# A change to a kernel

A Trainium2 kernel in raw Bass. Each change is traced through the code before it is run; then its result is given, and at the end why.

## The inputs

From the reference program:

~~~python
D_MODEL = 2048
BATCH = 1
SEQ = 256
DEPTH = 1
HEAD_DIM = 128
N_FOX_HEADS = 8
N_MOBA_HEADS = 8
FOX_WIDTH = N_FOX_HEADS * HEAD_DIM
MOBA_WIDTH = N_MOBA_HEADS * HEAD_DIM
MIX_WIDTH = FOX_WIDTH + MOBA_WIDTH
FOX_Q_BLOCK = 128
MOBA_BLOCK = 256
MOBA_TOPK = 3
MOBA_Q_CHUNK = 32
REL_BUCKETS = 32
REL_MAX_DIST = 128
N_GROUPS = 4
EXPERTS_PER_GROUP = 4
N_EXPERTS = N_GROUPS * EXPERTS_PER_GROUP
EXPERT_TOPK = 2
D_EXPERT = 512
EPS = 1e-6
NEG = -1e30
kernel_name = 'hymba_fox_moba_hmoe_layer'
_drawn_inputs = setup_inputs
def setup_inputs(seed: int = 0) -> dict:
    key = jax.random.key(seed)
    ks = jax.random.split(key, 20)
    f32 = jnp.float32
    L = DEPTH
    nrm = jax.random.normal
    x = nrm(ks[0], (BATCH, SEQ, D_MODEL), f32)
    attn_norm_g = 1.0 + 0.02 * nrm(ks[1], (L, D_MODEL), f32)
    w_qkv = nrm(ks[2], (L, D_MODEL, 3 * MIX_WIDTH), f32) * D_MODEL ** -0.5
    w_fg = nrm(ks[3], (L, D_MODEL, N_FOX_HEADS), f32) * (0.1 * D_MODEL ** -0.5)
    w_in = jnp.concatenate([w_qkv, w_fg], axis=-1)
    b_forget = 4.0 + 0.5 * nrm(ks[4], (L, N_FOX_HEADS), f32)
    fox_out_norm_g = 1.0 + 0.02 * nrm(ks[5], (L, FOX_WIDTH), f32)
    moba_out_norm_g = 1.0 + 0.02 * nrm(ks[6], (L, MOBA_WIDTH), f32)
    rel_bias = 0.5 * nrm(ks[7], (N_MOBA_HEADS, REL_BUCKETS), f32)
    w_out = nrm(ks[8], (L, MIX_WIDTH, D_MODEL), f32) * MIX_WIDTH ** -0.5
    ffn_norm_g = 1.0 + 0.02 * nrm(ks[9], (L, D_MODEL), f32)
    w_group_router = nrm(ks[10], (L, D_MODEL, N_GROUPS), f32) * D_MODEL ** -0.5
    b_group_router = 0.01 * nrm(ks[11], (L, N_GROUPS), f32)
    w_expert_router = nrm(ks[12], (L, D_MODEL, N_GROUPS, EXPERTS_PER_GROUP), f32) * D_MODEL ** -0.5
    b_expert_router = 0.01 * nrm(ks[13], (L, N_GROUPS, EXPERTS_PER_GROUP), f32)
    w_gate = nrm(ks[14], (L, N_EXPERTS, D_MODEL, D_EXPERT), f32) * D_MODEL ** -0.5
    w_up = nrm(ks[15], (L, N_EXPERTS, D_MODEL, D_EXPERT), f32) * D_MODEL ** -0.5
    w_down = nrm(ks[16], (L, N_EXPERTS, D_EXPERT, D_MODEL), f32) * D_EXPERT ** -0.5
    final_norm_g = 1.0 + 0.02 * nrm(ks[17], (D_MODEL,), f32)
    return {'x': x, 'attn_norm_g': attn_norm_g, 'w_in': w_in, 'b_forget': b_forget,
            'fox_out_norm_g': fox_out_norm_g, 'moba_out_norm_g': moba_out_norm_g, 'rel_bias': rel_bias,
            'w_out': w_out, 'ffn_norm_g': ffn_norm_g, 'w_group_router': w_group_router,
            'b_group_router': b_group_router, 'w_expert_router': w_expert_router,
            'b_expert_router': b_expert_router, 'w_gate': w_gate, 'w_up': w_up, 'w_down': w_down,
            'final_norm_g': final_norm_g}
def setup_inputs(seed=0):
    import zlib
    import numpy as np
    out = dict(_drawn_inputs(seed))
    spreads = {}
    factors = {'fox_out_norm_g': 11.647,
     'moba_out_norm_g': 11.44,
     'b_group_router': 27.175,
     'b_expert_router': 62.211,
     'final_norm_g': 7.968,
     'ffn_norm_g': 8.0}
    for name, (base, spread) in spreads.items():
        noise = np.random.default_rng([zlib.crc32(name.encode()), seed]).standard_normal(out[name].shape)
        drawn = base * np.exp(spread * noise) if base else spread * noise
        out[name] = jnp.asarray(drawn.astype(out[name].dtype))
    for name, factor in factors.items():
        out[name] = (out[name] * factor).astype(out[name].dtype)
    return out
~~~

## The kernel

This version passes the check below. Parts that the changes do not touch are left out, as marked.

~~~python
from contextlib import ExitStack
import numpy as np
import concourse.bass as bass
from concourse import mybir
ALU = mybir.AluOpType
ACT = mybir.ActivationFunctionType
AX = mybir.AxisListType
F32 = mybir.dt.float32
F32R = mybir.dt.float32r
I32 = mybir.dt.int32
P = 128
T = 256
HALF = T // P
D = 2048
KD = D // P
HD = 128
HEADS = 16
FOX = 8
GROUP_H = 4
HEAD_GROUPS = HEADS // GROUP_H
NE = 16
F = 512
KF = F // P
CAP = 64
PAIRS = NE // 2
# ... lines 26 to 28 left out
NEG = -1e30
BUCKETS = 32
SCALE = HD ** -0.5
# ... lines 32 to 40 stand in the diff
SLOTS_PAIR = 2 * (2 * KD // KPS + KF * D // SLOT)
SLOTS_PASS = PAIRS * SLOTS_PAIR
N_HALVES = 2 * (SLOTS_IN + SLOTS_OUT)
SPLITS = 4
HALF_SLOT = SLOT // 2
assert SLOTS_QKV % RING == 0 and 2 * SLOTS_PAIR % MOE_RING == 0
COLS, C_N = {}, 0
for _name, _n in (("gT", 3 * KD), ("relT", HEADS), ("onehot", 384), ("ident", P), ("tri", P), ("ones", P),
                  ("strict", P), ("window", CAP), ("ramp", 4), ("steps", 4), ("wf", KD * FOX + 24),
                  ("wr", KD * (NG + NE) + 12), ("bf", HALF * FOX), ("rb", HALF * (NG + NE)), ("add4", NG + NE)):
# ... lines 51 to 54 left out
def small_table(i):
# ... lines 56 to 70 left out
    put("gT", gains.reshape(3 * KD, P).T)
    put("wf", i["w_in"][0, :, 3 * D:].reshape(KD, P, FOX).transpose(1, 0, 2))
    routers = np.concatenate([i["w_group_router"][0], i["w_expert_router"][0].reshape(D, NE)], 1)
    put("wr", routers.reshape(KD, P, NG + NE).transpose(1, 0, 2))
# ... lines 75 to 91 left out
def layer(nc, x_in, xT_in, small_in, w_in, w_out, w_gate, w_up, w_down, g_final, out):
    ctx = ExitStack()
    with ctx:
        def sem(name):
            return ctx.enter_context(nc.semaphore(name))
# ... lines 97 to 109 left out
        extra = sb("extra", [P, 4, SLOT])
        gfin = sb("gfin", [P, D])
        sg = sb("sg", [P, F])
        hid = sb("hid", [P, F])
        hidT = sb("hidT", [P, KF, P])
        pickD = sb("pickD", [P, HALF, 2 * CAP])
        pickW = sb("pickW", [P, HALF, 2 * CAP])
        y_sum = sb("y_sum", [P, HALF, D])
        early_a = sb("early_a", [P, 4, SLOT])
# ... lines 119 to 126 left out
        early_b = sb("early_b", [P, 2, SLOT])
        ring = sb("ring", [P, RING, SLOT])
# ... lines 129 to 134 left out
        xeT = heads[:, :].rearrange("p (k s) -> p k s", k=KD)
# ... lines 136 to 138 left out
        y_slots = rows[:, :]
        small = sb("small", [P, C_N])
        def of(name, rows_=P):
# ... lines 142 to 144 left out
        window, ramp, gT = of("window"), of("ramp"), of("gT")
# ... lines 146 to 151 left out
        pickWT = sb("pickWT", [P, T])
# ... lines 153 to 173 left out
        bank = [ctx.enter_context(nc.psum_tensor(f"bank{i}", [P, 512], F32)) for i in range(8)]
        xT_in_s = [sem(f"xT_loaded{c}") for c in range(4)]
        x_loaded, gfin_loaded = sem("x_loaded"), sem("gfin_loaded")
        first_half_in = sem("first_half_in")
        parts_ready = sem("parts_ready")
        parts_moved = sem("parts_moved")
        first_loaded, small_loaded = sem("first_loaded"), sem("small_loaded")
        slot_in = [sem(f"slot_in{s}") for s in range(RING)]
# ... lines 182 to 187 stand in the diff
        band_stored, c_stored, bias_loaded = sem("band_stored"), sem("c_stored"), sem("bias_loaded")
        bias_ready = sem("bias_ready")
        squares = sem("squares")
# ... lines 191 to 205 left out
        routed_pe, pass_ready = sem("routed_pe"), sem("pass_ready")
        y_begun = sem("y_begun")
        pickD_ready, pickW_ready = sem("pickD_ready"), sem("pickW_ready")
# ... lines 209 to 215 stand in the diff
        out_ready, out_stored = sem("out_ready"), sem("out_stored")
        window_ready = sem("window_ready")
        dve_step, act_step = sem("dve_step"), sem("act_step")
# ... lines 219 to 224 left out
        gT_cols = COLS["gT"].start
        OUT_ORDER = [(kind, cb, 2 * kind + j) for kind in range(2) for cb in range(4) for j in range(2)]
        GATHER_BANKS = (6, 7, 4, 5)
        LAST_BANKS = (0, 1, 6, 7)
# ... lines 229 to 240 stand in the diff
            def __init__(self, eng, own):
                self.eng, self.own, self.n = eng, own, 0
            def __call__(self, ins):
# ... lines 244 to 246 left out
        def half_block(n):
            s, part = divmod(n, 2)
            return s, s % RING, slice(part * HALF_SLOT, (part + 1) * HALF_SLOT)
        @block.sync
        def _(sp):
            def qkv_load(hg, s, first):
                b, j = divmod(s, KD // KPS)
                kind, half = divmod(hg, 2) if first else (hg // 2, hg % 2)
                col = kind * 3072 + half * 512 + b * 1024
                if not first or s >= RING:
                    sp.wait_ge(halves_split, 2 * (hg * SLOTS_QKV + s - RING + 1))
                sp.dma_start(ring[:, s % RING, :].rearrange("p (k n) -> p k n", k=KPS),
                             w_in_v[:, j, :, bass.ds(col, 512)]).then_inc(slot_in[s % RING], 16)
            sp.dma_start(small[:, 0:FIRST_COLS], small_in[:, 0:FIRST_COLS]).then_inc(first_loaded, 16)
            def xT_load(c):
                sp.dma_start(xT[:, 4 * c:4 * c + 4, :], xT_in[:, 4 * c:4 * c + 4, :]).then_inc(xT_in_s[c], 16)
            xT_load(0)
            for part, landed in enumerate((first_half_in, slot_in[0])):
                sp.dma_start(ring[:, 0, part * HALF_SLOT:(part + 1) * HALF_SLOT].rearrange("p (k n) -> p k n", k=2),
                             w_in_v[:, 0, 2 * part:2 * part + 2, 0:512]).then_inc(landed, 16)
# ... lines 267 to 271 left out
            sp.dma_start(small[:, FIRST_COLS:], small_in[:, FIRST_COLS:]).then_inc(small_loaded, 16)
            for s in range(3, SLOTS_QKV):
                qkv_load(0, s, True)
                if s == 4:
                    for h in range(HALF):
                        sp.dma_start(x[:, h, :], x_in[0, h * P:(h + 1) * P, :]).then_inc(x_loaded, 16)
# ... lines 278 to 294 stand in the diff
                sp.dma_start(ring[:, n % RING, :].rearrange("p (k n) -> p k n", k=KPS),
                             w_out_v[:, j, :, cb * 512:(cb + 1) * 512]).then_inc(slot_in[n % RING], 16)
# ... lines 297 to 317 stand in the diff
            sp.wait_ge(pass_ready, 1)
            passes = sp.value_load(n_pass[0:1, 0:1], min_val=1, max_val=T // CAP)
            with sp.If(passes > 1):
                with sp.Fori(1, passes) as p:
                    with sp.Fori(0, PAIRS // 2) as body:
                        body_loads(body, p * SLOTS_PASS + body * (2 * SLOTS_PAIR))
            for n in range(4):
                h, cols = n // 2, slice(n % 2 * (D // 2), (n % 2 + 1) * (D // 2))
                sp.wait_ge(out_ready, n + 1)
                sp.dma_start(out[0, h * P:(h + 1) * P, cols], x[:, h, cols]).then_inc(out_stored, 16)
            sp.wait_ge(out_stored, 16 * 4)
        @block.scalar
        def _(act):
            own = Own(act, act_step)
            for s in (exps_ready, gate_read, y_moved_act, t_moved):
                act.sem_inc(s, FREE)
# ... lines 334 to 336 left out
            def high(h, n):
# ... lines 338 to 341 left out
                else:
                    act.wait_ge(slot_in[at], 16 * (SLOTS_QKV // RING * h + s // RING + 1))
                if not (isinstance(h, int) and done < SPLITS):
                    act.wait_ge(halves_used, done - SPLITS + 1)
                nc.scalar.activation(w_hi[:, n % SPLITS, :], ring[:, at, cols], ACT.Copy).then_inc(halves_hi, 1)
            act.wait_ge(first_loaded, 16)
            for k in range(KD):
                if k % 4 == 0:
                    act.wait_ge(xT_in_s[k // 4], 16)
                nc.scalar.activation(hT_hi[:, k, :], xT[:, k, :], ACT.Copy,
                                     scale=gT[:, k:k + 1]).then_inc(hT_hi_ready, 1)
# ... lines 353 to 355 left out
            def attend(h, s):
                g = h - 1
                def turned(a):
                    act.wait_ge(t_full, FREE + 4 * g + a + 1)
                    act.wait_ge(pv_full, FREE + 4 * g + a)
                    nc.scalar.activation(prT[:, :], bank[7][:, 0:3 * P], ACT.Copy).then_inc(t_moved, 1)
                def exps(a):
                    act.wait_ge(nmx_ready, 4 * g + a + 1)
                    act.wait_ge(t_full, FREE + 4 * g + a)
# ... lines 365 to 368 left out
                def outputs(a):
                    n = 4 * g + a
                    act.wait_ge(pv_full, FREE + n + 1)
                    act.wait_ge(sq_added, 1 + n)
                    src = bank[4 + a % 2][:, 0:T]
                    nc.scalar.activation(oT_hi[:, bass.ds(n, 1), :].rearrange("p o t -> p (o t)"), src, ACT.Copy,
                                         scale=small[:, bass.ds(gT_cols + KD + n, 1)])
                    nc.scalar.activation(sq[:, :], src, ACT.Square).then_inc(o_hi_ready, 1)
# ... lines 377 to 382 left out
            def period(h, s, attending):
# ... lines 384 to 387 left out
                if s == SLOTS_QKV - 1:
                    act.wait_ge(halves_used, 2 * SLOTS_QKV * h + 2 * s + 2)
                    if attending:
                        act.wait_ge(pv_full, FREE + 4 * h)
# ... lines 392 to 408 left out
            with act.Fori(1, HEAD_GROUPS) as h:
# ... lines 410 to 418 left out
            def new_xT(cb):
                act.wait_ge(xt_full, 2 * cb + 1)
                nc.scalar.activation(newT[:, 4 * cb:4 * cb + 2, :], tokens_of(bank[XT_BANK[cb]][:, :]),
                                     ACT.Copy).then_inc(xt_moved_act, 1)
            for i in range(SLOTS_OUT):
                if i in (12, 14):
                    new_xT(i // 2 - 6)
                if 2 * i + 4 < 2 * SLOTS_OUT:
# ... lines 427 to 429 left out
                if 2 * i + 5 < 2 * SLOTS_OUT:
# ... lines 431 to 438 left out
            new_x(3)
            new_xT(3)
            root(4)
# ... lines 442 to 470 stand in the diff
                                     accum_out=ssq[:, 12 + n:13 + n]).then_inc(squares, 1)
                if n == 5:
                    root(5, slice(0, 1))
            root(6, slice(1, 2))
        @block.gpsimd
        def _(pool):
# ... lines 477 to 480 left out
            for w, n, gains in ((wf, FOX, gT[:, 0:KD]), (wr, NG + NE, gT[:, 2 * KD:3 * KD])):
                by_block = w[:, 0:KD * n].rearrange("p (k n) -> p k n", k=KD)
                nc.gpsimd.tensor_tensor(by_block, by_block, gains.unsqueeze(2).to_broadcast([P, KD, n]),
                                        ALU.mult).then_inc(wsmall_ready, 1)
# ... lines 485 to 494 left out
            def group_bias(g):
                pool.wait_ge(bias_loaded, 32 * (g + 1))
                if g:
                    pool.wait_ge(s_moved, FREE + 4 * g)
# ... lines 499 to 508 left out
            for n in range(HEADS):
                pool.wait_ge(o_hi_ready, n + 1)
                pool.wait_ge(sq_added, 1 + n)
                dst = sqs[:, n // FOX, :]
# ... lines 513 to 526 stand in the diff
                    beside()
                dve.wait_ge(ms_ready, k)
                dve.wait_ge(sd_ready, k + (k > 4))
                guess, error = r0[:, cols], r1[:, cols]
                own(nc.vector.reciprocal(guess, sd[:, cols]))
                own(nc.vector.tensor_tensor(error, guess, guess, ALU.mult))
                own(nc.vector.tensor_tensor(error, error, ms[:, cols], ALU.mult))
                own(nc.vector.tensor_scalar(error, error, -0.5, 1.5, ALU.mult, ALU.add))
                own(nc.vector.tensor_tensor(rs[:, k - 1 if row is None else row, cols], guess, error, ALU.mult))
            def low(h, n):
# ... lines 537 to 539 left out
                ins = nc.vector.tensor_tensor(w_lo[:, n % SPLITS, :], ring[:, at, cols],
                                              w_hi[:, n % SPLITS, :].bitcast(F32), ALU.subtract)
                ins.then_inc(halves_split, 1)
            dve.wait_ge(small_pe, 1)
            nc.vector.tensor_copy(band, bank[7][0:HEADS, 0:384]).then_inc(small_dve, 1)
            for k in range(KD):
                dve.wait_ge(hT_hi_ready, k + 1)
                nc.vector.scalar_tensor_tensor(out=hT_lo[:, k, :], in0=xT[:, k, :], scalar=gT[:, k:k + 1],
                                               in1=hT_hi[:, k, :].bitcast(F32), op0=ALU.mult,
# ... lines 549 to 552 left out
            def attend(h, s, part):
                g = h - 1
                def scores(a):
# ... lines 556 to 558 left out
                    dve.wait_ge(exps_ready, FREE + 4 * g + a)
# ... lines 560 to 564 left out
                    dve.wait_ge(s_moved, FREE + 4 * g + a + 1)
# ... lines 566 to 568 left out
                def probs(a):
                    dve.wait_ge(exps_ready, FREE + 4 * g + a + 1)
                    nc.vector.reciprocal(rinv[:, :], rsum[:, :]).then_inc(pr_ready, 1)
                    dve.wait_ge(pr_ready, FREE + 2 * (4 * g + a) + 1)
# ... lines 573 to 589 left out
            def by_head(h, s, dst, first_bank, scale, moved):
                dve.wait_ge(halves_used, 2 * SLOTS_QKV * h + 2 * s)
                for n in range(2):
                    nc.vector.tensor_tensor(dst[:, 2 * n:2 * n + 2, :], tokens_of(bank[first_bank + n][:, :]),
                                            scale[:, :].unsqueeze(1).to_broadcast([P, 2, T]),
                                            ALU.mult).then_inc(moved, 1)
# ... lines 596 to 649 left out
            def add_out(kind, cb):
                i = OUT_ORDER.index((kind, cb, 2 * kind + 1))
                dve.wait_ge(halves_used, 2 * (SLOTS_IN + i + 1))
# ... lines 653 to 662 left out
            for i in range(SLOTS_OUT):
# ... lines 664 to 675 left out
                if i in (1, 8):
                    dve.wait_ge(sums_full, 1 + i // 8)
                    rsqrt(2 + i // 8, bank[5 if i == 1 else 7][:, 256:258], D // 2)
                    dve.sem_inc(sums_read, 1)
# ... lines 680 to 701 left out
            best1, best2, first = rt[:, :, 40:44], rt[:, :, 44:48], rt[:, :, 48:52]
# ... lines 703 to 709 left out
            dve.wait_ge(parts_ready, 1)
            nc.vector.tensor_copy(hid[:, 0:T], bank[4][:, 0:T]).then_inc(parts_moved, 1)
# ... lines 712 to 722 left out
            for h in range(HALF):
                last = nc.vector.scalar_tensor_tensor(
                    out=rt[:, h, 100:116], in0=rt[:, h, 68:84], scalar=NEG, in1=rt[:, h, 4:20], op0=ALU.mult,
# ... lines 726 to 729 left out
            step(TT(hit, hit, ramp44, ALU.mult))
            step(TR(first, hit, AX.X, ALU.max))
            step(TT(hot2, hit, per_group(first), ALU.is_equal))
            step(TT(hot1, hot1, hot2, ALU.add))
            TT(wide_mask, hot1, per_group(g_hot), ALU.mult).then_inc(small_dve, 1)
# ... lines 735 to 739 left out
            step(TT(exp_e, exp_e, per_group(e_sum), ALU.mult))
            step(TT(exp_e, exp_e, hot1, ALU.mult))
# ... lines 742 to 744 left out
            own(nc.vector.scalar_tensor_tensor(out=pos[:, :, 0:NE], in0=ranks, scalar=1.0, in1=mask[:, :, :],
                                               op0=ALU.add, op1=ALU.mult))
# ... lines 747 to 750 left out
            def pick(dst, pair, ready):
                for half in range(HALF):
                    for e in range(2):
                        n = 2 * pair + e
                        n = slice(n, n + 1) if isinstance(n, int) else bass.ds(n, 1)
                        weight = rs[:, 3, half:half + 1] if dst is pickD else comb[:, half, n]
                        last = nc.vector.tensor_scalar(dst[:, half, e * CAP:(e + 1) * CAP], window, pos[:, half, n],
                                                       weight, ALU.is_equal, ALU.mult)
                last.then_inc(ready, 1)
            pick(pickD, 0, pickD_ready)
            step(TR(e_sum, exp_e, AX.X, ALU.add))
            step(nc.vector.reciprocal(e_sum, e_sum))
            step(TT(e_sum, e_sum, g_hot, ALU.mult))
            step(TT(e_sum, e_sum, per_half(g_sum), ALU.mult))
            step(TT(weight, exp_e, per_group(e_sum), ALU.mult),
                 nc.vector.tensor_scalar(pos[:, :, NE:], pos[:, :, 0:2], -float(CAP), None, ALU.add))
# ... lines 767 to 806 stand in the diff
                dve.wait_ge(squares, HALF + 8 + 4 * (h + 1))
                own(nc.vector.tensor_reduce(ssq[:, 20 + h:21 + h], ssq[:, 12 + 4 * h:16 + 4 * h], AX.X, ALU.add))
            def finish(h, part):
                cols = slice(part * (D // 2), (part + 1) * (D // 2))
                nc.vector.scalar_tensor_tensor(out=x[:, h, cols], in0=y_sum[:, h, cols], scalar=rs[:, 4, h:h + 1],
                                               in1=gfin[:, cols], op0=ALU.mult, op1=ALU.mult).then_inc(out_ready, 1)
# ... lines 813 to 817 left out
            dve.wait_ge(gfin_loaded, 16)
# ... lines 819 to 821 left out
            finish(1, 0)
            finish(1, 1)
        @block.tensor
# ... lines 825 to 830 stand in the diff
                nc.tensor.matmul(dst, hi, rhs_of(rhs[1]), start=False, stop=False)
                return nc.tensor.matmul(dst, lo, rhs_of(rhs[0]), start=False, stop=last)
            def half_product(h, n, lhs, dst, k0, k_first, k_last):
                pe.wait_ge(halves_split, 2 * SLOTS_QKV * h + n + 1)
                for half in range(HALF):
                    for kk in range(2):
                        last = split_product(bank[dst + half][:, :], lhs, (w_hi, w_lo), k0 + kk,
# ... lines 838 to 840 left out
                last.then_inc(halves_used, 1)
            def narrow_product(dst, tokens, w, n, ks, first, last):
                for k in ks:
                    quad = slice(k % 4 * QUAD, (k % 4 + 1) * QUAD)
                    ins = nc.tensor.matmul(dst[quad, 0:T], w[:, k * n:k * n + QUAD], tokens[:, k, :],
                                           start=k < first + 4, stop=k > last - 4)
                return ins
            def add_quarters(dst, parts, n):
                for half in range(HALF):
                    ins = nc.tensor.matmul(dst[:, half * QUAD:half * QUAD + n], parts[:, half * P:(half + 1) * P],
# ... lines 851 to 855 left out
            def attend(h, s):
                g = h - 1
                def scores(a):
# ... lines 859 to 861 left out
                    pe.wait_ge(s_moved, FREE + 4 * g + a)
                    for qt in range(HALF):
                        dst = bank[6][:, 0:P] if qt == 0 else bank[6][:, P:3 * P]
                        n = (qt + 1) * P
                        last = nc.tensor.matmul(dst, qT[:, a, qt * P:n], kT[:, a, 0:n], start=True, stop=True)
                    last.then_inc(s_full, 1)
                def values(a):
                    pe.wait_ge(t_moved, FREE + 4 * g + a + 1)
                    pe.wait_ge(v_moved, 2 * h)
                    if a >= 2:
                        pe.wait_ge(o_moved, FREE + 4 * g + a - 1)
                    dst, v = bank[4 + a % 2], v_tok[:, :, a * HD:(a + 1) * HD]
# ... lines 874 to 876 left out
                def turn(a):
                    pe.wait_ge(pr_ready, FREE + 2 * (4 * g + a) + 2)
                    pe.wait_ge(t_moved, FREE + 4 * g + a)
# ... lines 880 to 888 left out
            def turned_product(h, n, dst, k0):
                pe.wait_ge(halves_split, 2 * SLOTS_QKV * h + n + 1)
                for kk in range(2):
                    k = k0 + kk
                    for a in range(GROUP_H):
                        to = bank[dst + a // 2][:, a % 2 * T:(a % 2 + 1) * T]
# ... lines 895 to 900 left out
                last.then_inc(halves_used, 1)
            def period(h, s, attending):
                b, j = divmod(s, KD // KPS)
                if attending and j == 0:
                    pe.wait_ge((q_moved, k_moved, v_moved)[b], 2 * h)
                    if b == 2:
                        pe.wait_ge(o_moved, FREE + 4 * h)
# ... lines 908 to 916 left out
            for s in range(SLOTS_QKV):
# ... lines 918 to 920 left out
                if s == 3:
                    pe.wait_ge(small_loaded, 16)
                    pe.wait_ge(wsmall_ready, 1)
                    narrow_product(bank[6], xT, wf, FOX, range(KD), 0, KD - 1).then_inc(small_pe, 1)
# ... lines 925 to 962 left out
            for i, (kind, cb, j) in enumerate(OUT_ORDER):
                dst = OUT_BANKS[kind, cb]
                if j == 2 * kind:
# ... lines 966 to 968 left out
                    elif (kind, cb) in ((0, 2), (0, 3)):
                        pe.wait_ge(fox_added, 2 * cb - 2)
                    elif (kind, cb) in ((1, 2), (1, 3)):
                        pe.wait_ge(fox_added, 2 * cb + 2)
                    if (kind, cb) == (1, 0):
                        pe.wait_ge(o_moved, FREE + HEADS)
                    if (kind, cb) == (1, 1):
                        pe.wait_ge(sums_read, 2)
                for part in range(2):
                    half_product(HEAD_GROUPS, 2 * i + part, (oT_hi, oT_lo), dst, KPS * j + 2 * part, 8 * kind,
# ... lines 979 to 996 left out
            route(3).then_inc(parts_ready, 1)
            pe.wait_ge(parts_moved, 1)
            add_quarters(bank[5], hid, NG + NE).then_inc(routed_pe, 1)
            pe.wait_ge(small_dve, 7)
            masks = mask[:, :, :].rearrange("p h e -> p (h e)")
            nc.tensor.matmul(bank[1][:, 0:2 * NE], strict, masks, start=True, stop=False, skip_group_check=True)
            nc.tensor.matmul(bank[1][:, NE:3 * NE], ones, masks, start=False, stop=False, skip_group_check=True)
            nc.tensor.matmul(bank[1][:, 2 * NE:3 * NE], ones, mask[:, 0, :], start=False, stop=True,
# ... lines 1005 to 1016 stand in the diff
                    if c == 2:
                        pe.wait_ge(y_moved_dve, FREE + 2 * q)
                    for k in range(4):
                        for half in range(HALF):
                            kd = 4 * c + k
                            last = nc.tensor.matmul(bank[GATHER_BANKS[c]][:, k * P:(k + 1) * P],
                                                    x[:, half, kd * P:(kd + 1) * P], pickD[:, half, :],
                                                    start=(half == 0), stop=(half == HALF - 1))
                    last.then_inc(g_full, 1)
                gather(0)
                for m in range(2):
                    for j in range(KD // KPS):
                        if m == 0 and j < 3:
                            gather(j + 1)
                        if m == 0:
                            pe.wait_ge(g_moved, 4 * q + j + 1)
                        if j == 0:
                            pe.wait_ge((gate_read, hid_ready)[m], FREE + q)
                        at = 2 * (m * (KD // KPS) + j)
                        s = [landed(at + e) for e in range(2)]
                        for k in range(KPS):
                            kd = KPS * j + k
                            for e in range(2):
                                last = nc.tensor.matmul(bank[m][e * CAP:(e + 1) * CAP, :],
                                                        xeT[:, kd, e * CAP:(e + 1) * CAP],
                                                        s[e][:, k * 512:(k + 1) * 512],
# ... lines 1043 to 1058 stand in the diff
                        last.then_inc(wt_full, 1)
                pe.wait_ge(hid_ready, FREE + q + 1)
                for k in range(KF):
                    last = nc.tensor.transpose(bank[6][:, k * P:(k + 1) * P], hid[:, k * P:(k + 1) * P], ident)
                last.then_inc(hidT_full, 1)
                pe.wait_ge(hidT_moved, q + 1)
                pe.wait_ge(wt_moved, q + 1)
                for k in range(KF):
                    s = [landed(2 * (2 * KD // KPS + k) + e) for e in range(2)]
                    for cb in range(4):
                        for e in range(2):
                            last = nc.tensor.matmul(bank[2 + cb][e * CAP:(e + 1) * CAP, :],
                                                    hidT[:, k, e * CAP:(e + 1) * CAP],
                                                    s[e][:, cb * 512:(cb + 1) * 512],
# ... lines 1073 to 1089 stand in the diff
    import concourse.bacc as bacc
    from concourse.bass_utils import run_bass_kernel_spmd
    nc = bacc.Bacc("TRN2", target_bir_lowering=False, num_devices=1)
    i = {n: np.asarray(a) for n, a in inputs.items()}
    arrays = {
        "x": i["x"],
        "xT": i["x"][0].T.reshape(KD, P, T).transpose(1, 0, 2),
        "small": small_table(i),
        "w_in": i["w_in"], "w_out": i["w_out"], "w_gate": i["w_gate"], "w_up": i["w_up"], "w_down": i["w_down"],
        "g_final": i["final_norm_g"],
# ... lines 1100 to 1107 left out
~~~

## The check

Each version is built for the chip and then run in the instruction-level simulator with its race detector on. The run must end, and the outputs must be finite and agree with the reference within bounds. A version can fail by a data race, a semaphore race, a deadlock, NaN or inf, wrong values, a read of memory that it has not written, or a refusal by the build. The simulator fills memory that was never written with NaN and refuses most reads of bytes that still belong to an earlier tile. The race detector takes semaphore waits and drains, with what follows from them, as order. Queue order serves between TensorE's matmuls and transposes, except in the row-tile case below; on another engine it does not order a compute instruction's write after an earlier compute instruction's read, whatever the distance. It also counts as data races, when nothing orders them, two engines on one PSUM bank and 32-partition quadrant, reads included; two matmuls from different row tiles of one tiling mode into one bank and quadrant; and two Pool instructions in which different Q7 cores both read or both write the same 16 partitions, the cores being counted from each operand's start partition. A wait on an engine's compute instruction covers its earlier compute instructions. Most reads of SBUF or PSUM bytes last written under another tensor's name are refused, padding included.

## Change 1, to the kernel above

~~~diff
--- before.py
+++ after.py
@@ -32,9 +32,11 @@
 SLOT = 2048
 RING = 6
 MOE_RING = 16
+ONCE = 4
 EARLY = 6
 KPS = SLOT // 512
 FREE = 1
+SCATTERS = 8
 SLOTS_QKV = 3 * KD // KPS
 SLOTS_IN = HEAD_GROUPS * SLOTS_QKV
 SLOTS_OUT = (D // 512) * KD // KPS
@@ -182,6 +184,7 @@
         halves_hi, halves_split = sem("halves_hi"), sem("halves_split")
         halves_used = sem("halves_used")
         moe_in = [sem(f"moe_in{s}") for s in range(MOE_RING)]
+        once_in = [sem(f"once_in{s}") for s in range(ONCE)]
         moe_used = sem("moe_used")
         hT_hi_ready, hT_ready = sem("hT_hi_ready"), sem("hT_ready")
         wsmall_ready = sem("wsmall_ready")
@@ -209,7 +212,6 @@
         g_full, g_moved = sem("g_full"), sem("g_moved")
         hidT_full, hidT_moved = sem("hidT_full"), sem("hidT_moved")
         scat_full, scat_moved = sem("scat_full"), sem("scat_moved")
-        y_zero = sem("y_zero")
         wt_full, wt_moved = sem("wt_full"), sem("wt_moved")
         gate_read, hid_ready = sem("gate_read"), sem("hid_ready")
         y_moved_act, y_moved_dve = sem("y_moved_act"), sem("y_moved_dve")
@@ -229,12 +231,18 @@
         LAST_ORDER = (0, 2, 1, 3)
         XT_BANK = {0: 4, 1: 6, 2: 6, 3: 0}
         OUT_BANKS = {(0, 0): 0, (0, 1): 2, (0, 2): 0, (0, 3): 2, (1, 0): 4, (1, 1): 6, (1, 2): 0, (1, 3): 2}
-        def moe_slot(j):
-            s = j % MOE_RING
+        def moe_slot(j, first=False):
+            if first and MOE_RING <= j < MOE_RING + ONCE:
+                s = j - MOE_RING
+                return (y_sum[:, 0, :], y_sum[:, 1, :], gfin[:, :], y_slots)[s], once_in[s], 0
+            turn, s = divmod(j if first and j < MOE_RING else j - ONCE, MOE_RING)
             if s < EARLY:
-                return early_a[:, s, :] if s < 4 else early_b[:, s - 4, :]
-            s -= EARLY
-            return ring[:, (SLOTS_IN + SLOTS_OUT + s) % RING, :] if s < RING else extra[:, s - RING, :]
+                to = early_a[:, s, :] if s < 4 else early_b[:, s - 4, :]
+            elif s < EARLY + RING:
+                to = ring[:, (SLOTS_IN + SLOTS_OUT + s - EARLY) % RING, :]
+            else:
+                to = extra[:, s - EARLY - RING, :]
+            return to, moe_in[s], turn
         def tokens_of(cols):
             return cols.rearrange("p (k t) -> p k t", k=2)
         class Own:
@@ -278,17 +286,17 @@
             with sp.Fori(1, HEAD_GROUPS) as hg:
                 for s in range(SLOTS_QKV):
                     qkv_load(hg, s, False)
-            def moe_load(j, pair, j_in_pair):
+            def moe_load(j, pair, j_in_pair, first=False):
                 c, e = divmod(j_in_pair, 2)
                 n = KD // KPS
                 w, c = ((w_gate_v, c), (w_up_v, c - n), (w_down_v, c - 2 * n))[min(c // n, 2)]
                 src = w[:, bass.ds(2 * pair + e, 1), c]
-                dst = moe_slot(j)
+                dst, landed, _ = moe_slot(j, first)
                 if w is w_down_v:
                     src = src.rearrange("p o d -> p (o d)")
                 else:
                     dst, src = dst.rearrange("p (k f) -> p k f", k=KPS), src.rearrange("p o k f -> p (o k) f")
-                sp.dma_start(dst, src).then_inc(moe_in[j % MOE_RING], 16)
+                sp.dma_start(dst, src).then_inc(landed, 16)
             for i, (_, cb, j) in enumerate(OUT_ORDER):
                 n = SLOTS_IN + i
                 sp.wait_ge(halves_split, 2 * (n - RING + 1))
@@ -297,21 +305,25 @@
                 if i == 7:
                     sp.wait_ge(halves_used, 2 * SLOTS_IN)
                 if i in (7, 9):
-                    moe_load(i - 7, 0, i - 7)
-                    moe_load(i - 6, 0, i - 6)
+                    moe_load(i - 7, 0, i - 7, True)
+                    moe_load(i - 6, 0, i - 6, True)
                 if i == 12:
                     sp.wait_ge(pv_full, FREE + HEADS)
-                    moe_load(4, 0, 4)
-                    moe_load(5, 0, 5)
+                    moe_load(4, 0, 4, True)
+                    moe_load(5, 0, 5, True)
             def body_loads(body, base, first=False):
                 for j in range(EARLY if first else 0, 2 * SLOTS_PAIR):
-                    if not first or j >= MOE_RING:
+                    if first and j < EARLY + RING:
+                        sp.wait_ge(halves_split, 2 * (SLOTS_IN + SLOTS_OUT - RING + 1 + j - EARLY))
+                    elif first and j < MOE_RING + ONCE:
+                        sp.wait_ge(halves_used, N_HALVES)
+                        if j == MOE_RING + ONCE - 1:
+                            sp.wait_ge(parts_ready, 1)
+                    elif first and j < 2 * MOE_RING + ONCE:
+                        sp.wait_ge(moe_used, j - ONCE - MOE_RING + 1)
+                    else:
                         sp.wait_ge(moe_used, base + (j - MOE_RING + 1))
-                    elif j < EARLY + RING:
-                        sp.wait_ge(halves_split, 2 * (SLOTS_IN + SLOTS_OUT - RING + 1 + j - EARLY))
-                    else:
-                        sp.wait_ge(halves_used, N_HALVES)
-                    moe_load(j, 2 * body + j // SLOTS_PAIR, j % SLOTS_PAIR)
+                    moe_load(j, 2 * body + j // SLOTS_PAIR, j % SLOTS_PAIR, first)
             body_loads(0, 0, True)
             with sp.Fori(1, PAIRS // 2) as body:
                 body_loads(body, body * (2 * SLOTS_PAIR))
@@ -442,29 +454,31 @@
             act.wait_ge(small_dve, 8)
             nc.scalar.activation(less[:, :, :], less[:, :, :], ACT.Exp).then_inc(small_act, 1)
             act.wait_ge(pass_ready, 1)
-            act.dma_start(gfin[:, :], g_final.partition_broadcast(P)).then_inc(gfin_loaded, 16)
-            for h in range(HALF):
-                nc.scalar.activation(y_sum[:, h, :], x[:, h, :], ACT.Copy).then_inc(y_begun, 1)
             passes = act.value_load(n_pass[0:1, 0:1], min_val=1, max_val=T // CAP)
-            with act.Fori(0, passes) as p:
-                with act.Fori(0, PAIRS) as i:
-                    q = p * PAIRS + i
-                    base = q * SLOTS_PAIR
-                    act.wait_ge(moe_used, base + 8)
-                    act.wait_ge(hid_ready, FREE + q)
-                    nc.scalar.activation(sg[:, :], bank[0][:, :], ACT.Silu).then_inc(gate_read, 1)
-                    act.wait_ge(hidT_full, q + 1)
-                    nc.scalar.activation(hidT[:, :, :].rearrange("p k s -> p (k s)"), bank[6][:, :],
-                                         ACT.Copy).then_inc(hidT_moved, 1)
-                    act.wait_ge(moe_used, base + SLOTS_PAIR)
-                    for cb in range(2):
-                        nc.scalar.activation(y_slots[:, cb * 512:(cb + 1) * 512], bank[2 + cb][:, :],
-                                             ACT.Copy).then_inc(y_moved_act, 1)
+            def pair(q, first=False):
+                base = q * SLOTS_PAIR
+                act.wait_ge(moe_used, base + 8)
+                act.wait_ge(hid_ready, FREE + q)
+                nc.scalar.activation(sg[:, :], bank[0][:, :], ACT.Silu).then_inc(gate_read, 1)
+                act.wait_ge(hidT_full, q + 1)
+                nc.scalar.activation(hidT[:, :, :].rearrange("p k s -> p (k s)"), bank[6][:, :],
+                                     ACT.Copy).then_inc(hidT_moved, 1)
+                act.wait_ge(moe_used, base + SLOTS_PAIR)
+                for cb in range(2):
+                    nc.scalar.activation(y_slots[:, cb * 512:(cb + 1) * 512], bank[2 + cb][:, :],
+                                         ACT.Copy).then_inc(y_moved_act, 1)
+                if first:
+                    act.dma_start(gfin[:, :], g_final.partition_broadcast(P)).then_inc(gfin_loaded, 16)
+                    for h in range(HALF):
+                        nc.scalar.activation(y_sum[:, h, :], x[:, h, :], ACT.Copy).then_inc(y_begun, 1)
+            pair(0, True)
+            with act.Fori(1, passes * PAIRS) as q:
+                pair(q)
             nc.scalar.activation(sd[:, :], ms[:, :], ACT.Sqrt).then_inc(sd_ready, 1)
             for n in range(8):
                 h, cb = divmod(n, 4)
                 cb = LAST_ORDER[cb]
-                act.wait_ge(scat_moved, passes * (8 * PAIRS) + n + 1)
+                act.wait_ge(scat_moved, passes * (SCATTERS * PAIRS) + n + 1)
                 if n >= 2:
                     act.wait_ge(squares, HALF + 8 + n - 1)
                 nc.scalar.activation((sg, hid)[n % 2][:, :], y_sum[:, h, cb * 512:(cb + 1) * 512], ACT.Square,
@@ -513,14 +527,12 @@
                 nc.gpsimd.tensor_tensor(dst, dst, sq[:, :], ALU.add).then_inc(sq_added, 1)
                 if n % GROUP_H == GROUP_H - 1 and n < HEADS - 1:
                     group_bias(n // GROUP_H + 1)
-            nc.gpsimd.memset(pickWT[:, :], 0.0)
-            pool.wait_ge(parts_ready, 1)
-            nc.gpsimd.memset(y_slots, 0.0).then_inc(y_zero, 1)
         @block.vector
         def _(dve):
             own = Own(dve, dve_step)
             for s in (s_moved, y_moved_dve, hid_ready, pr_ready, o_moved):
                 dve.sem_inc(s, FREE)
+            dve.sem_inc(scat_moved, SCATTERS)
             def rsqrt(k, sums, width, row=None, cols=slice(0, 2), beside=None):
                 nc.vector.tensor_scalar(ms[:, cols], sums, 1.0 / width, EPS, ALU.mult, ALU.add).then_inc(ms_ready, 1)
                 if beside:
@@ -767,40 +779,49 @@
             step(nc.vector.tensor_copy(comb[:, :, NE:], comb[:, :, 0:2]))
             dve.wait_ge(pass_ready, 1)
             passes = dve.value_load(n_pass[0:1, 0:1], min_val=1, max_val=T // CAP)
-            with dve.Fori(0, passes) as p:
-                with dve.Fori(0, PAIRS) as i:
-                    q = p * PAIRS + i
-                    base = q * SLOTS_PAIR
-                    for c in range(4):
-                        dve.wait_ge(g_full, 4 * q + c + 1)
-                        nc.vector.tensor_tensor(
-                            xeT[:, 4 * c:4 * c + 4, :],
-                            bank[GATHER_BANKS[c]][:, :].rearrange("p (k s) -> p k s", k=4),
-                            gT[:, 2 * KD + 4 * c:2 * KD + 4 * c + 4].unsqueeze(2).to_broadcast([P, 4, P]),
-                            ALU.mult).then_inc(g_moved, 1)
-                    dve.wait_ge(wt_full, FREE + q)
-                    pick(pickW, i, pickW_ready)
+            def pair(q, i, first=False):
+                base = q * SLOTS_PAIR
+                for c in range(4):
+                    dve.wait_ge(g_full, 4 * q + c + 1)
+                    nc.vector.tensor_tensor(
+                        xeT[:, 4 * c:4 * c + 4, :],
+                        bank[GATHER_BANKS[c]][:, :].rearrange("p (k s) -> p k s", k=4),
+                        gT[:, 2 * KD + 4 * c:2 * KD + 4 * c + 4].unsqueeze(2).to_broadcast([P, 4, P]),
+                        ALU.mult).then_inc(g_moved, 1)
+                dve.wait_ge(wt_full, FREE + q)
+                pick(pickW, i, pickW_ready)
+                if not first:
                     dve.wait_ge(y_begun, HALF)
                     for n in range(8):
                         cb, h = divmod(n, HALF)
-                        dve.wait_ge(scat_full, 8 * q + n + 1)
+                        dve.wait_ge(scat_full, SCATTERS * q + n + 1)
                         part = y_sum[:, h, cb * 512:(cb + 1) * 512]
                         nc.vector.tensor_tensor(part, part, bank[7 - n % 2][:, :], ALU.add).then_inc(scat_moved, 1)
-                    dve.wait_ge(wt_full, FREE + q + 1)
-                    nc.vector.tensor_copy(pickWT[:, :], bank[2][:, 0:T]).then_inc(wt_moved, 1)
-                    dve.wait_ge(gate_read, FREE + q + 1)
-                    dve.wait_ge(moe_used, base + 16)
-                    nc.vector.tensor_tensor(hid[:, :], sg[:, :], bank[1][:, :], ALU.mult).then_inc(hid_ready, 1)
-                    pick(pickD, i + 1, pickD_ready)
-                    dve.wait_ge(moe_used, base + SLOTS_PAIR)
-                    for cb in range(2, 4):
-                        nc.vector.tensor_copy(y_slots[:, cb * 512:(cb + 1) * 512],
-                                              bank[2 + cb][:, :]).then_inc(y_moved_dve, 1)
+                dve.wait_ge(wt_full, FREE + q + 1)
+                nc.vector.tensor_copy(pickWT[:, :], bank[2][:, 0:T]).then_inc(wt_moved, 1)
+                dve.wait_ge(gate_read, FREE + q + 1)
+                dve.wait_ge(moe_used, base + 16)
+                nc.vector.tensor_tensor(hid[:, :], sg[:, :], bank[1][:, :], ALU.mult).then_inc(hid_ready, 1)
+                pick(pickD, i + 1, pickD_ready)
+                dve.wait_ge(moe_used, base + SLOTS_PAIR)
+                for cb in range(2, 4):
+                    nc.vector.tensor_copy(y_slots[:, cb * 512:(cb + 1) * 512],
+                                          bank[2 + cb][:, :]).then_inc(y_moved_dve, 1)
+            def next_window(p):
                 nc.vector.tensor_scalar(window, window, float(CAP), None, ALU.add).then_inc(window_ready, 1)
                 dve.wait_ge(window_ready, p + 1)
+            pair(0, 0, True)
+            with dve.Fori(1, PAIRS) as i:
+                pair(i, i)
+            next_window(0)
+            with dve.If(passes > 1):
+                with dve.Fori(1, passes) as p:
+                    with dve.Fori(0, PAIRS) as i:
+                        pair(p * PAIRS + i, i)
+                    next_window(p)
             def add_last(n):
                 h, cb = n // 4, LAST_ORDER[n % 4]
-                dve.wait_ge(scat_full, passes * (8 * PAIRS) + n + 1)
+                dve.wait_ge(scat_full, passes * (SCATTERS * PAIRS) + n + 1)
                 part = y_sum[:, h, cb * 512:(cb + 1) * 512]
                 nc.vector.tensor_tensor(part, part, bank[LAST_BANKS[n % 4]][:, :], ALU.add).then_inc(scat_moved, 1)
             def total(h):
@@ -825,6 +846,7 @@
         def _(pe):
             for s in (pv_full, wt_full, t_full):
                 pe.sem_inc(s, FREE)
+            pe.sem_inc(scat_full, SCATTERS)
             def split_product(dst, lhs, rhs, k, cols, rhs_of, first, last):
                 hi, lo = lhs[0][:, k, cols], lhs[1][:, k, cols]
                 nc.tensor.matmul(dst, hi, rhs_of(rhs[0]), start=first, stop=False)
@@ -1005,12 +1027,12 @@
                              skip_group_check=True).then_inc(routed_pe, 1)
             pe.wait_ge(pass_ready, 1)
             passes = pe.value_load(n_pass[0:1, 0:1], min_val=1, max_val=T // CAP)
-            def pair(body, u):
+            def pair(body, u, first=False):
                 q = body * 2 + u
                 def landed(j):
-                    j += u * SLOTS_PAIR
-                    pe.wait_ge(moe_in[j % MOE_RING], 16 * (j // MOE_RING + 1) + body * (16 * 2 * SLOTS_PAIR // MOE_RING))
-                    return moe_slot(j)
+                    to, loaded, turn = moe_slot(u * SLOTS_PAIR + j, first)
+                    pe.wait_ge(loaded, 16 * (turn + 1) + body * (16 * 2 * SLOTS_PAIR // MOE_RING))
+                    return to
                 def gather(c):
                     if c == 0:
                         pe.wait_ge(pickD_ready, q + 1)
@@ -1043,16 +1065,16 @@
                                                         start=(kd == 0), stop=(kd == KD - 1))
                                 if k == KPS - 1:
                                     last.then_inc(moe_used, 1)
-                    if m == 0:
-                        pe.wait_ge(y_zero, 1)
+                    if m == 0 and not (first and u == 0):
                         pe.wait_ge(y_moved_act, FREE + 2 * q)
                         for n in range(8):
                             cb, half = divmod(n, HALF)
                             if n >= 2:
-                                pe.wait_ge(scat_moved, 8 * q + n - 1)
+                                pe.wait_ge(scat_moved, SCATTERS * q + n - 1)
                             nc.tensor.matmul(bank[7 - n % 2][:, :], pickWT[:, half * P:(half + 1) * P],
                                              y_slots[:, cb * 512:(cb + 1) * 512], start=True,
                                              stop=True).then_inc(scat_full, 1)
+                    if m == 0:
                         pe.wait_ge(pickW_ready, q + 1)
                         for half in range(HALF):
                             last = nc.tensor.transpose(bank[2][:, half * P:(half + 1) * P], pickW[:, half, :], ident)
@@ -1073,17 +1095,18 @@
                                                     start=(k == 0), stop=(k == KF - 1))
                             if cb == 3:
                                 last.then_inc(moe_used, 1)
-            with pe.Fori(0, passes) as p:
-                with pe.Fori(0, PAIRS // 2) as body:
-                    for u in range(2):
-                        pair(p * (PAIRS // 2) + body, u)
+            for u in range(2):
+                pair(0, u, True)
+            with pe.Fori(1, passes * (PAIRS // 2)) as body:
+                for u in range(2):
+                    pair(body, u)
             pairs = passes * PAIRS
             for n in range(8):
                 half, cb = n // 4, LAST_ORDER[n % 4]
                 if n < 4:
                     pe.wait_ge((y_moved_act, y_moved_dve)[cb // 2], FREE + 2 * pairs - 1 + cb % 2)
                 else:
-                    pe.wait_ge(scat_moved, 8 * pairs + n - 3)
+                    pe.wait_ge(scat_moved, SCATTERS * pairs + n - 3)
                 nc.tensor.matmul(bank[LAST_BANKS[n % 4]][:, :], pickWT[:, half * P:(half + 1) * P],
                                  y_slots[:, cb * 512:(cb + 1) * 512], start=True, stop=True).then_inc(scat_full, 1)
 def kernel(**inputs):
~~~

### Trace

1. Hunks in order.
 - `ONCE = 4` and `SCATTERS = 8` appear, with semaphores `once_in0..3`; `y_zero` goes.
 - `moe_slot(j, first)` now returns buffer, semaphore and turn. First-trip loads 16..19 go to `y_sum[:, 0]`, `y_sum[:, 1]`, `gfin` and `y_slots`.
 - SP: `moe_load` and `body_loads` take `first`, with new waits.
 - ACT: the `gfin` load and `y_sum` copies move behind pair 0; pairs run as `pair(0, True)` and one loop.
 - Pool: the memsets of `pickWT` and `y_slots` and their waits go.
 - DVE: `scat_moved` starts at 8, pair 0 skips the adds, and the loops are split with an `If`.
 - PE: `scat_full` starts at 8, pair 0 skips the scatter matmuls, `landed` uses the returned turn, and one loop covers later bodies.

2. Do writer and reader agree on slots? `SLOTS_PAIR` = 2*(8+4) = 24, so a body has 48 loads.
 - First body: j 0..15 take slots 0..15 at turn 0. j = 20 gives divmod(16,16): turn 1, slot 0. j = 36 gives turn 2, slot 0. j = 47 gives divmod(43,16): turn 2, slot 11.
 - Slots 0..11 get three loads and slots 12..15 get two.
 - Body 1, j = 0: divmod(-4,16) = (-1,12). PE waits 16*0 + 48 = 48 on slot 12, its third load. j = 4: slot 0, turn 0, wait 16 + 48 = 64, its fourth load. j = 47 waits 48 + 48 = 96 on slot 11, its sixth.
 - Each later body adds three loads, 48, to every slot. The negative turn is harmless because the wait it gives, 48, is that slot's third load.

3. Can a load overwrite a slot before its reader? `moe_used` counts consumed loads in load order, since each `e` and chunk increments once.
 - j = 20 waits `j - ONCE - MOE_RING + 1` = 1, which is load 0, the previous holder. j = 35 waits 16, load 15.
 - j = 36 waits 0 + 21, load 20. Body 1, j = 0 waits 48 - 15 = 33, load 32. j = 47 there waits 80, load 79.
 - Later passes use `p * SLOTS_PASS` = 192p, matching four bodies of 48. No early overwrite appears.

4. Who touches the four one-time buffers?
 - j = 16..19 have `c` = 8, 9, so they are `w_down_v` rows of 2048 values, which fit `[P, D]`. PE waits `once_in` at 16*(0+1) and body is Python 0.
 - ACT writes `y_slots` columns 0..1023 after `moe_used` ≥ 24, and DVE writes the rest after the same value. PE has then read loads 16..19.
 - The `gfin` DMA and `y_sum` copies come after that same ACT wait, and `once_in` → PE → `moe_used` orders them behind SP's DMAs.
 - Names stay the same, and every byte read is written by a full-row DMA first. PE may read all four as SBUF operands.

5. Are the one-time buffers free when loaded? j = 16..18 now wait `halves_used` at `N_HALVES`; `y_sum` and `gfin` used to be first written after `pass_ready`.
 - The printed lines show no earlier access to `y_sum` or `gfin`. Whether they share bytes with a buffer used in routing depends on lines 97 to 137, partly left out.
 - `extra`, the neighbouring allocation, is loaded behind the same value.
 - For `y_slots`, j = 19 adds `parts_ready` ≥ 1, the wait that Pool's memset had. Pool's preceding `o_hi_ready` waits are implied by the finished out-projection that `N_HALVES` names.
 - `parts_ready` comes from `route(3)`, before any expert work, so SP blocking there cannot starve PE.

6. Does anything still need the memsets? `pickWT` is written by DVE in pair 0 after `wt_full` ≥ 2, and its first reader is the scatter of pair 1 behind `wt_moved` ≥ 1. After its use for load 19, `y_slots` is read first in that scatter too: PE has waited `y_moved_dve` ≥ 3 in `gather(2)` and waits `y_moved_act` ≥ 3. Both halves are written. The removed scatter of pair 0 multiplied zeros, so the value is unchanged.

7. Do the scatter counts fit the initial 8?
 - q = 1: PE's first scatter raises `scat_full` to 9, and DVE waits 8*1 + 0 + 1 = 9. PE at n = 2 waits `scat_moved` ≥ 9, the first add. At n = 7 it waits 14, which frees bank 6 after the add for n = 5.
 - q = 7: adds end at 64. With one pass, `add_last(0)` waits 65, ACT waits 65, and PE at n = 4 waits 65. All match.
 - Each initial increment sits on the engine that later increments the semaphore, ahead of its instructions, so no rival incrementer arises.

8. PSUM banks without the scatter in pair 0: could the transpose of `pickW` into bank 2 collide? Bank 2 is free at `pass_ready`, and in pair 1 the wait `y_moved_act` ≥ 3 precedes it. Gathers into banks 6, 7, 4, 5 are read by DVE before `g_moved` 1..4, which PE waits in m = 0. Bank 6 then takes the `hid` transposes behind `hid_ready` ≥ 2. In pair 1, scatter n = 1 reaches bank 6 after `hidT_moved` ≥ 1 and `g_moved` ≥ 8. Closed.

9. DVE neighbours. The skipped adds carried waits. The next writes are `pickWT` (no reader yet), `hid` behind `moe_used` ≥ 16, and `pickD` behind that too, after all four gathers. `xeT` in pair 1 is rewritten after `moe_used` ≥ 24. `pick(pickW, 0)` takes the integer path, giving slices 0 and 1.
 `next_window(0)` waits 1 and `next_window(p)` waits p + 1, as each increments once. It runs after `i` = 7, whose `pick(pickD, 8)` has used the shifted `pos` columns. The picks, wait and two copies before the window write keep their order, so no new adjacency is made.

10. `y_sum` ordering: ACT copies `x` after its moves in pair 0. DVE waits `y_begun` ≥ 2 from pair 1 on, and even one pass has seven such pairs. ACT reaches the copies with no dependency on pair 1, so no cycle forms. `finish` overwrites `x` after this wait, closing that hazard.

11. Loop bounds: ACT runs q = 1..8·passes - 1 and PE runs bodies 1..4·passes - 1; DVE runs 7 more pairs plus 8 per later pass. The counts agree. Bounds such as `passes * PAIRS` are register expressions like the `pairs` value already used in waits. Four semaphores are added and one removed.

12. The riskiest new access is SP's early DMA into `y_sum`, `gfin` and `y_slots`. Its later side closes by `act.wait_ge(moe_used, base + SLOTS_PAIR)`, and its earlier side by `halves_used` at `N_HALVES` and `parts_ready`, apart from possible byte sharing in unprinted allocation lines. No printed line yields a fault, so the forecast is a pass.

Verdict before the run: it passes the check (chance of passing: 80 in 100).

### Result

The version passed the check.

## Why change 1 passed

A near version failed with a data race:

~~~text
RaceCondition: Single-core race (core 0)
WRITE(gfin) without proper synchronization with prior op WRITE(gfin) that updates once_in2 to 16, but this WRITE only waited on once_in2 >= 0. Both are SDMA packets (numbered per (queue, engine) ring, over the whole run, in the order their producers registered them): prior is packets on HWDGE queue of SP (qSPDynamicHW) engines 0,1,2,3,4,5,6,7,8,9,10,11,12,13,14,15 (#91 on engine 0); current is packets on HWDGE queue of Activation (qActDynamicHW) engines 0,1,2,3,4,5,6,7,8,9,10,11,12,13,14,15 (#0 on engine 0): different DMA queues, and nothing but a waited semaphore orders packets across queues. [cut]
[cut]
~~~

From that version to this one (the hunks that bear on the fault; 8 others are left out):

~~~diff
--- before.py
+++ after.py
@@ -463,12 +464,12 @@
                 nc.scalar.activation(hidT[:, :, :].rearrange("p k s -> p (k s)"), bank[6][:, :],
                                      ACT.Copy).then_inc(hidT_moved, 1)
+                act.wait_ge(moe_used, base + SLOTS_PAIR)
+                for cb in range(2):
+                    nc.scalar.activation(y_slots[:, cb * 512:(cb + 1) * 512], bank[2 + cb][:, :],
+                                         ACT.Copy).then_inc(y_moved_act, 1)
                 if first:
                     act.dma_start(gfin[:, :], g_final.partition_broadcast(P)).then_inc(gfin_loaded, 16)
                     for h in range(HALF):
                         nc.scalar.activation(y_sum[:, h, :], x[:, h, :], ACT.Copy).then_inc(y_begun, 1)
-                act.wait_ge(moe_used, base + SLOTS_PAIR)
-                for cb in range(2):
-                    nc.scalar.activation(y_slots[:, cb * 512:(cb + 1) * 512], bank[2 + cb][:, :],
-                                         ACT.Copy).then_inc(y_moved_act, 1)
             pair(0, True)
             with act.Fori(1, passes * PAIRS) as q:
~~~

The easiest place to break is the second use of the one-time load buffers. SP loads expert weights for j = 18 into `gfin[:, :]`, signalling `once_in[2]`, and ACT later issues its own DMA of `g_final` into the same bytes from another queue. Only a waited semaphore orders the two. In this version ACT first runs `act.wait_ge(moe_used, base + SLOTS_PAIR)`, that is 24 at pair 0. PE increments `moe_used` for load 18 only after `landed` waited `once_in2` ≥ 16 and the matmuls read the buffer, so both the earlier write and its readers precede the new DMA. The same wait covers the `y_sum` copies against loads 16 and 17.

In the near version the `if first:` block stood above that wait, after only the `hidT` move. ACT had by then no wait that implied load 18. The message says so: the Activation-queue WRITE(gfin) "only waited on once_in2 >= 0", the prior write being on SP's queue. The rule, that nothing but a waited semaphore orders packets across queues, is in the message, and the Trainium skill's DMA page agrees.

The other 8 hunks between the two versions are not printed, so nothing is claimed for them here.

On a chip. No chip run of this version is shown, and a pass in the simulator leaves that open.

The trace in hindsight. The forecast was right. Step 4 decided it: it named the ACT wait at 24 and the chain `once_in` → PE → `moe_used` that the near version lacked before the `gfin` DMA. Steps 2, 3 and 7 recount correctly: j = 20 is turn 1 slot 0, body 1 waits 33 for j = 0, and the first add waits 9. Step 5 says "The printed lines show no earlier access to `y_sum` or `gfin`", and that holds: the old first writes, in the removed lines, came after `pass_ready`. Step 5 rested on left-out allocation lines for byte sharing and on unprinted routing code; the pass settles that doubt for the simulator only.

To carry over. When a buffer gets an extra early load from one DMA queue and a later DMA from another, check that the later issuer has already waited on a count that implies the first load landed and was read, and that this wait stands above the new DMA.
